# A change to a kernel

A Trainium2 kernel in raw Bass. Each change is traced through the code before it is run; then its result is given, and at the end why.

## The inputs

From the reference program:

~~~python
D_MODEL = 2048
BATCH = 1
SEQ = 256
DEPTH = 2
EXPAND = 2
D_INNER = EXPAND * D_MODEL
PLE_DIM = 256
N_MIXERS = 2
POOL_WINDOWS = (2, 4, 8, 16)
N_POOL_GROUPS = len(POOL_WINDOWS)
POOL_GROUP_DIM = D_INNER // N_POOL_GROUPS
LRU_HEADS = 16
LRU_BLOCK = D_INNER // LRU_HEADS
CONV_WIDTH = 4
LRU_C = 8.0
RMS_EPS = 1e-6
N_POOL_LAYERS = (DEPTH + 1) // 2
N_LRU_LAYERS = DEPTH // 2
MLA_HEADS = 8
MLA_NOPE = 128
MLA_ROPE = 64
MLA_QK = MLA_NOPE + MLA_ROPE
MLA_V = 128
MLA_Q_RANK = 512
MLA_KV_RANK = 512
MLA_WIDTH = MLA_HEADS * MLA_V
ROPE_THETA = 10000.0
Q_BLOCK = 128
SGU_GROUPS = 8
SGU_CHUNK = 128
SGU_WIDTH = 1024
SGU_GROUP_DIM = SGU_WIDTH // SGU_GROUPS
GLA_HEADS = 4
GLA_DK = 128
GLA_DV = 256
GLA_GATE_RANK = 16
GLA_TAU = 16.0
GLA_CHUNK = 128
GLA_WIDTH = GLA_HEADS * GLA_DV
N_BRANCH = 3
BRANCH_WIDTH = 1024
EPS = 1e-6
IN_COLS = sum(IN_SIZES)
IN_SPLITS = tuple(int(c) for c in np.cumsum(IN_SIZES)[:-1])
_drawn_inputs = setup_inputs
def setup_inputs(seed=0):
    out = dict(first_inputs(seed))
    for name, value in second_inputs(seed + 1).items():
        if name != "x":
            out[name + "_2"] = value
    return out
def setup_inputs(seed=0):
    import zlib
    import numpy as np
    out = dict(_drawn_inputs(seed))
    spreads = {}
    factors = {'conv_b': 3.203,
     'lru_ba': 8.0,
     'lru_bx': 8.0,
     'g_ple_in': 3.72,
     'norm_g_2': 8.0,
     'mla_cq_norm_2': 8.0,
     'mla_ckv_norm_2': 8.0,
     'mla_w_uq_2': 3.654,
     'mla_q_norm_2': 8.0,
     'mla_k_norm_2': 8.0,
     'sgu_v_norm_2': 8.0,
     'sgu_b_s_2': 8.0,
     'gla_w_a2_2': 5.455,
     'gla_b_a_2': 8.0,
     'gla_o_norm_2': 8.0}
    for name, (base, spread) in spreads.items():
        noise = np.random.default_rng([zlib.crc32(name.encode()), seed]).standard_normal(out[name].shape)
        drawn = base * np.exp(spread * noise) if base else spread * noise
        out[name] = __import__('jax').numpy.asarray(drawn.astype(out[name].dtype))
    for name, factor in factors.items():
        out[name] = (out[name] * factor).astype(out[name].dtype)
    return out
~~~

## The kernel

This version passes the check below. Parts that the changes do not touch are left out, as marked.

~~~python
from contextlib import ExitStack
import numpy as np
import concourse.bass as bass
from concourse import mybir
P = 128
HALF = P // 2
T = 256
D = 2048
DI = 4096
ND = D // P
NI = DI // P
PLE = 256
NP_ = PLE // P
UNIT_TILES = 8
# ... lines 15 to 29 left out
G_HEADS, G_DK, G_TAU, LEVELS = 4, 128, 16.0, 8
# ... lines 31 to 39 left out
class Product:
    def __init__(self, depth, operand):
        self.depth, self.operand = depth, operand
# ... lines 43 to 73 left out
class Side:
    def __init__(self, *works):
        self.works = [[w, next(w, None)] for w in works]
    def run(self, now):
        for w in self.works:
            while w[1] is not None and w[1] <= now:
                w[1] = next(w[0], None)
    def finished(self):
        return all(w[1] is None for w in self.works)
# ... lines 83 to 106 left out
def build(nc, weights, x_in, p_in, channels, inv_counts, tables, positions, w_a2, w_s, b_s, x_scratch,
          out):
    with ExitStack() as ctx:
        def sb(name, shape, dt=F32, into=ctx):
            return into.enter_context(nc.sbuf_tensor(name, shape, dt))
        def sem(name):
            return ctx.enter_context(nc.semaphore(name))
# ... lines 114 to 128 left out
        ones_col, eps_col, eps4_col, eps128_col = (power[:, 2:3], power[:, 3:4], power[:, 1:2],
# ... lines 130 to 153 left out
        latent = place("latent", 32, [P, 8, 2 * T], F32R)
        pos_int = place("pos_int", 96, [P, T], mybir.dt.int32)
        gqk, g_v = place("gqk", 0, [P, 8, T]), place("g_v", 8, [P, 2, 1024])
        g_x, g_e = place("g_x", 16, [P, 4, T]), place("g_e", 20, [P, 4, T])
        g_d = [place("g_d0", 16, [P, 4, T]), place("g_d1", 20, [P, 4, T])]
        b_cum, g_q = place("b_cum", 24, [P, 4, T]), place("g_q", 28, [P, 4, T])
        v_gla, wa2 = place("v_gla", 48, [P, 8, T]), place("wa2", 56, [P, 512])
        g_o, g_a = place("g_o", 96, [P, 8, T]), place("g_a", 104, [P, 3, P])
        g_sq, g_rstd = place("g_sq", 105.5, [P, 2, T]), place("g_rstd", 107.5, [P, T])
# ... lines 163 to 183 left out
        pm = ctx.enter_context(nc.psum_tensor("pm", [P, 3, 2 * T], F32))
# ... lines 185 to 207 left out
        gla_diff, gla_decay, gla_q, gla_k, gla_scores, gla_out, gla_sq, gla_normed = (
            sem("gla_diff"), sem("gla_decay"), sem("gla_q"), sem("gla_k"), sem("gla_scores"),
            sem("gla_out"), sem("gla_sq"), sem("gla_normed"))
# ... lines 211 to 222 left out
        def col(name, m, n=1):
            c = COLUMN[name]
            return chan[:, c + m:c + m + n]
        from_xs = lambda turn, k: xs[:, k, :]
        from_inner = lambda turn, k: inner[:, k, :]
        stages = []
        def stage(name, products, turns, signals, count=None, readers=None):
            s = Stage(name, products, turns, readers or "D" * len(products))
            s.layer = layer
            s.counts = {}
            s.signals, s.count = signals, count or turns * len(products)
            s.n_banks = LRU_BANKS if name == "lru" else BANKS
            stages.append(s)
        for layer in range(2):
# ... lines 237 to 241 left out
            else:
                stage("conv", [Product(ND, from_xs) for _ in range(4)], NI // 4, "q p")
                lru = []
                for h in range(4):
                    lru += [Product(2, lambda turn, k, h=h: inner[:, turn * 8 + 2 * h + k, :])
                            for _ in range(4)] + [Product(ND, from_xs) for _ in range(2)]
                stage("lru", lru, HEADS // 4, "t q p", count=NI,
                      readers="AAAADD" * 4)
            stage("squared", [Product(NI, from_inner) for _ in range(4)], ND // 4, "p", readers="AAAA")
            stage("plain", [Product(NP_, lambda turn, k: xs[:, ND - NP_ + k, :]) for _ in range(16)], 1, "",
                  readers="AAAD" * 4)
            stage("gate", [Product(ND, from_xs) for _ in range(4)], ND // 4, "t q p")
            stages[-1].counts = {"t": ND, "q": ND, "p": ND - 1}
# ... lines 255 to 262 stand in the diff
            stage("ukv", [Product(4, lambda turn, k: latent[:, 4 + k, :]) for _ in range(16)], 1, "")
            stage("zc", four(), 2, "t q p")
            stage("ub", four(), 2, "t q")
            stage("zb", four(), 2, "t q p")
            stage("za", four(), 2, "t q p")
# ... lines 268 to 297 left out
        for l in (2, 3):
            for which in ["enter", "cq", "ckv"] + [f"gla{h}" for h in range(G_HEADS)]:
                norms[l, which] = len(norms)
        ends = {(s.layer, s.name): s.end for s in stages}
        named = {(s.layer, s.name): s for s in stages}
        def at_unit(s, i, u):
# ... lines 304 to 309 stand in the diff
        def used_before(s, i, u):
            if u:
                return used(s, i, u - 1)
# ... lines 313 to 322 left out
        def read_end(s):
            return read_of(s, s.turns - 1, s.width - 1)
# ... lines 325 to 372 left out
        def _(pe):
            def products(s, i, ready, after, side):
                tile = 0
                for j, p in enumerate(s.products):
# ... lines 377 to 381 left out
                    while k < p.depth:
# ... lines 383 to 388 left out
                        for t in range(n):
                            if ready is not None:
                                ready(j, k + t)
                            w = slice((c + t) * P, (c + t + 1) * P)
                            x = p.operand(i, k + t)
# ... lines 394 to 399 stand in the diff
                            ins = nc.tensor.matmul(bank, w_lo[:, slot, w], p.operand(i, k + t)[:, 0:T],
# ... lines 401 to 408 stand in the diff
                wait(pe, root_ready, norms[l, which])
                for j, a in enumerate(source):
                    ins = nc.tensor.matmul(ms_bank[:, 0:T], mean_d[:, :], a,
                                           start=(j == 0), stop=(j == len(source) - 1))
                ins.then_inc(ms_ready, 1)
# ... lines 414 to 421 left out
            def fed_turn(s, f, which):
# ... lines 423 to 426 left out
                for u in range(s.units):
# ... lines 428 to 430 left out
                    for c, (k, j) in enumerate(tile_of):
                        if j == 0:
                            pe.wait_ge(xs_ready, f * ND + k + 1)
# ... lines 434 to 445 left out
            def turn_tiles(c, use, r, source):
                wait(pe, turn_read, (c * 3 + use) * 4 + r - 1)
                for t in range(4):
                    ins = nc.tensor.transpose(pm[:, r % 2, t * P:(t + 1) * P],
                                              source[:, t, (r // 2) * P:(r // 2 + 1) * P],
# ... lines 451 to 460 stand in the diff
                N = c * 2 * G_HEADS + n
                pe.wait_ge(gla_q, N + 1)
                pe.wait_ge(gla_k, N + 1)
                if n < 2:
                    pe.wait_ge(turn_read, c * 12 + 4)
                else:
                    pe.wait_ge(gla_scores_read, N - 1)
                for t in range(3 if half else 4):
                    m = 1 << (4 * half + t)
                    for chunk in range(2):
                        span = slice(chunk * P, (chunk + 1) * P)
                        second_half = g_q[:, t, span].rearrange("p (n b m) -> p n b m", b=2, m=m)[:, :, 1, :]
                        ins = nc.tensor.matmul(pm[:, half, t * P + chunk * HALF:t * P + (chunk + 1) * HALF],
                                               g_d[n % 2][:, t, span], second_half, start=True, stop=True)
                if half:
                    nc.tensor.matmul(pm[:, 1, 3 * P:4 * P], g_d[n % 2][:, 3, 0:P], g_q[:, 3, P:2 * P],
                                     start=True, stop=True)
                    wait(pe, gla_normed, c * G_HEADS + h)
                    for chunk in range(2):
                        span = slice(chunk * P, (chunk + 1) * P)
                        ins = nc.tensor.matmul(pm[:, 2, span], gqk[:, 4 + h, span], gqk[:, h, span],
                                               start=True, stop=True)
                ins.then_inc(gla_scores, 1)
            def gla_output(c, h):
                pe.wait_ge(gla_scores_read, c * 2 * G_HEADS + 2 * h + 2)
                for j in range(2):
                    v0, v1 = (g_v[:, b, h * T + j * P:h * T + (j + 1) * P] for b in range(2))
                    nc.tensor.matmul(pm[:, 2, j * T:j * T + P], v0, g_a[:, 0, :], start=True, stop=True)
                    nc.tensor.matmul(pm[:, 2, j * T + P:(j + 1) * T], v1, g_a[:, 1, :], start=True,
                                     stop=False)
                    ins = nc.tensor.matmul(pm[:, 2, j * T + P:(j + 1) * T], v0, g_a[:, 2, :],
# ... lines 492 to 498 stand in the diff
                wait(pe, att_done, c * A_HEADS)
                for h in range(G_HEADS):
                    ins = nc.tensor.matmul(pm[:, h // 2, (h % 2) * T:(h % 2 + 1) * T],
# ... lines 502 to 520 stand in the diff
                pe.wait_ge(pool_done, ends[c + 2, "vb"]["p"])
                pe.wait_ge(gla_scores_read, (c + 1) * 2 * G_HEADS)
                for tb in range(2):
                    ins = nc.tensor.matmul(pm[:, 0, tb:tb + 1], acc[:, tb * P:(tb + 1) * P],
                                           mean_d[:, 0:1], start=(tb == 0), stop=(tb == 1),
                                           skip_group_check=True)
                ins.then_inc(sgu_ms, 1)
                for r in range(4):
                    yield 52 + r
                    if r == 0:
                        pe.wait_ge(sgu_var, c + 1)
                    turn_tiles(c, 1, r, s_v[r % 2])
                for g in range(S_GROUPS):
                    q = c * S_GROUPS + g
                    yield 57 + 2 * (g // 2)
                    if g == 0:
                        pe.wait_ge(sgu_w, c + 1)
                        pe.wait_ge(turn_read, c * 12 + 8)
                    if g >= 2:
                        pe.wait_ge(sgu_read, q - 1)
                    for chunk in range(2):
                        ins = nc.tensor.matmul(pm[:, g % 2, chunk * P:(chunk + 1) * P],
                                               s_vt[:, chunk, g * P:(g + 1) * P], w_st[:, g, :],
                                               start=True, stop=True)
                    ins.then_inc(sgu_mix, 1)
            def attention_sums(c, r):
                pe.wait_ge(att_qsq, 4 * c + r + 1)
                half = r % 2
# ... lines 549 to 606 left out
            def attention(c):
                for r in range(4):
                    yield 59 + 2 * r
                    if r == 0:
                        pe.wait_ge(att_rsq, c + 1)
                        pe.wait_ge(gla_normed, (c + 1) * G_HEADS)
                    attention_sums(c, r)
                yield 66
                pe.wait_ge(sgu_read, (c + 1) * S_GROUPS)
                nc.tensor.matmul(pm[:, 0, 0:T], tab[:, TABLE["rep1"]], ka, start=True, stop=True)
                nc.tensor.matmul(pm[:, 0, T:2 * T], tab[:, TABLE["rep2"]], ka, start=True, stop=True)\
                    .then_inc(att_rep, 1)
                for r in range(4):
                    yield 69 + r
                    if r == 0:
                        pe.wait_ge(att_roped, c + 1)
                        pe.wait_ge(*read_end(named[c + 2, "ukv"]))
                    turn_tiles(c, 2, r, v_att[:, (r % 2) * 4:(r % 2) * 4 + 4, :])
                for r in range(2):
                    yield 74 + 2 * r
                    attention_spread(c, r)
                for h in range(A_HEADS + 2):
                    yield 79 + 3 * h
                    if h < A_HEADS:
                        attention_scores(c, h)
                    if h >= 2:
                        attention_output(c, h - 2)
                    if 1 <= h <= A_HEADS:
                        yield 80 + 3 * h
                        attention_turn(c, h - 1)
            side = None
            pe.wait_ge(consts_ready, 1)
            feeds = 0
            for n, s in enumerate(stages):
# ... lines 641 to 651 left out
                elif s.name == "plain":
# ... lines 653 to 655 left out
                    def out_square():
                        pe.wait_ge(pool_done, s.base["p"])
                        mean_square(l, "out", [acc[:, :]])
                    after = (3, out_square)
                elif s.name == "mix":
# ... lines 661 to 674 stand in the diff
                    products(s, i, None if i else ready, after, side)
                if s.name == "gate":
                    pe.wait_ge(pool_done, s.end["p"])
                    pe.wait_ge(sq_last, l + 1)
                    mean_square(l, "gate", [acc[:, :], val[:, 0, :]])
                if s.name == "mix":
                    assert side.finished()
                    side = None
        @block.scalar
        def _(sc):
# ... lines 685 to 735 left out
            def root(l, which, width=D, eps=eps_col):
                q = norms[l, which]
                sc.wait_ge(ms_ready, q + 1)
                wait(sc, rstd_ready, q)
                nc.scalar.activation(rms[:], ms_bank[:, 0:T], ACT.Sqrt, scale=D / width,
                                     bias=eps).then_inc(root_ready, 1)
# ... lines 742 to 745 left out
            def read_turned(c, use, r, dest, scale=None):
                sc.wait_ge(turned, (c * 3 + use) * 4 + r + 1)
                d = dest[:, r // 2, (r % 2) * 512:(r % 2 + 1) * 512]
                if scale is None:
                    ins = nc.scalar.activation(d, pm[:, r % 2, :], ACT.Copy)
                else:
# ... lines 752 to 760 stand in the diff
                sc.wait_ge(gla_diff, c * 2 * G_HEADS + n + 1)
# ... lines 762 to 791 stand in the diff
                sc.wait_ge(gla_scores, (c + 1) * 2 * G_HEADS)
                sc.dma_start(w_st[:], w_s[c]).then_inc(sgu_in, 16)
                sc.dma_start(b_st[:], b_s[c]).then_inc(sgu_in, 16)
                for r in range(4):
                    yield 53 + r
                    if r == 0:
                        sc.wait_ge(sgu_rstd, c + 1)
                    read_turned(c, 1, r, s_vt, s_rstd)
            def attention(c):
                for r in range(4):
                    yield 58 + 2 * r
                    if r == 0:
                        sc.wait_ge(*read_end(named[c + 2, "ukv"]))
                    wait(sc, att_qms, 4 * c + r)
                    source = (q_buf if r < 2 else k_buf)[:, 4 * (r % 2):4 * (r % 2) + 4, :]
                    nc.scalar.activation(q_sq[:, 0:4, :], source, ACT.Square).then_inc(att_qsq, 1)
# ... lines 808 to 814 left out
                for r in range(2):
                    yield 75 + 2 * r
                    sc.wait_ge(att_spread, 2 * c + r + 1)
                    for b in range(2):
                        at = 4 * r + 2 * b
                        nc.scalar.activation(k_rstd[:, at:at + 2, :].rearrange("p a b -> p (a b)"),
                                             pm[:, b, :], ACT.Copy, scale=float(D)).then_inc(att_krstd, 1)
                for h in range(A_HEADS + 2):
                    g = c * A_HEADS + h
                    if h >= 2:
                        yield 80 + 3 * h
                        sc.wait_ge(att_o, g - 1)
                        nc.scalar.activation(q_buf[:, h - 2, :], pm[:, 2, 0:T], ACT.Copy).then_inc(att_done, 1)
                    yield 81 + 3 * h
                    if 1 <= h <= A_HEADS:
                        sc.wait_ge(att_turned, g)
                        nc.scalar.activation(probs_t[:], pm[:, 1, 0:3 * P], ACT.Copy).then_inc(att_pt, 1)
# ... lines 832 to 846 left out
            side = None
            for n, s in enumerate(stages):
# ... lines 849 to 857 left out
                if s.name == "pooled":
                    nc.scalar.activation(tiny[:, 1, :], col("lru_L", 0, NI), ACT.Abs).then_inc(decay_e, 1)
# ... lines 860 to 862 left out
                    sc.wait_ge(res_ready, s.base["q"])
                    sc.dma_start(x_buf, x_scratch if l else x_in).then_inc(x_loaded, 16)
                    sc.dma_start(p_raw[:], p_in[l]).then_inc(p_loaded, 16)
# ... lines 866 to 875 stand in the diff
                    t = i * 4 + h
                    for j in range(4):
                        sc.wait_ge(pe_mark, product_end(s, i, 6 * h + j))
# ... lines 879 to 895 left out
                def turn(i):
                    for u in range(s.units):
# ... lines 898 to 953 left out
                        if s.name == "squared" and i == 1 and u == 3:
                            sc.wait_ge(p_loaded, 16 * (l + 1))
                            sc.wait_ge(pe_mark, s.mark0)
                            nc.scalar.activation(xs[:, ND - NP_:ND, 0:T], p_raw[:], ACT.Copy).then_inc(p_hi, 1)
                        if s.name == "plain" and u == 1:
                            root(l, "out")
# ... lines 960 to 966 stand in the diff
                                hi_tiles(5, "norm_g1", c)
                            if i < 3:
                                squares(5, i - 1)
                        if side is not None:
                            side.run(at_unit(s, i, u))
# ... lines 972 to 994 left out
                if s.name == "mix":
                    assert side.finished()
                    side = None
        @block.vector
        def _(ve):
# ... lines 1000 to 1009 left out
            def norm(l, which, dest):
                q = norms[l, which]
                ve.wait_ge(root_ready, q + 1)
                nc.vector.reciprocal(dest[:, 0:T], rms[:]).then_inc(rstd_ready, 1)
                ve.wait_ge(rstd_ready, q + 1)
            def update(f, chunk):
                k0, k1 = CHUNKS[chunk]
                o_ = o_buf[:, k0:k1, :]
                if f in (2, 4):
                    ve.wait_ge(scaled, (f // 2 - 1) * ND + k1)
# ... lines 1020 to 1022 left out
            def lows(f, gain, chunk):
                for k in range(*CHUNKS[chunk]):
                    ve.wait_ge(x_hi, f * ND + k + 1)
# ... lines 1026 to 1080 left out
            def rope_angles():
# ... lines 1082 to 1089 left out
                for part in TWO_PI:
                    link(nc.vector.scalar_tensor_tensor(out=ang, in0=n_, scalar=-part, in1=ang,
                                                        op0=ALU.mult, op1=ALU.add))
                pi = float(np.nextafter(np.float32(np.pi), np.float32(0)))
                link(nc.vector.tensor_scalar(ang, ang, pi, -pi, ALU.min, ALU.max))
                link(nc.vector.tensor_scalar(n_, ang, -1.0, None, ALU.mult))
                link(nc.vector.tensor_tensor(n_, ang, n_, ALU.max))
# ... lines 1097 to 1105 stand in the diff
                b_ = b_cum[:, h, :]
                for t in levels:
                    span = 2 << (4 * half + t)
                    by_span = b_.rearrange("p (n s) -> p n s", s=span)
                    mid = by_span[:, :, span // 2 - 1:span // 2]
                    ins = nc.vector.tensor_tensor(
                        g_d[n % 2][:, t, :].rearrange("p (n s) -> p n s", s=span), by_span,
                        mid.broadcast_to([P, T // span, span]), ALU.subtract)
                return ins
            def gla_select(c, n):
                h, half = divmod(n, 2)
                ve.wait_ge(gla_scores, c * 2 * G_HEADS + n + 1)
                if not half:
                    wait(ve, gla_out, c * G_HEADS + h)
                bits = lambda a: a.bitcast(mybir.dt.uint32)
                for t in range(3 if half else 4):
# ... lines 1122 to 1124 left out
                    ins = nc.vector.copy_predicated(
                        g_a[:, 0:2, :].rearrange("p c (n b m) -> p c n b m", b=2, m=m)[:, :, :, 1, :],
                        bits(mask.rearrange("p (n m) -> p n m", m=m))[:, None, :, :]
                        .broadcast_to([P, 2, HALF // m, m]),
                        pm[:, half, t * P:(t + 1) * P].rearrange("p (c n m) -> p c n m", c=2, m=m))
                    if half or t < 3:
                        link(ins)
                if half:
                    nc.vector.tensor_copy(g_a[:, 2, :], pm[:, 1, 3 * P:4 * P])
                    ins = nc.vector.copy_predicated(
                        g_a[:, 0:2, :], bits(tab[:, TABLE["ident"]])[:, None, :].broadcast_to([P, 2, P]),
# ... lines 1136 to 1155 stand in the diff
                        data1=g_x[:, h, :], initial=0.0, op0=ALU.mult, op1=ALU.add)
                link(ins)
# ... lines 1158 to 1180 stand in the diff
                                out=g_o[:, 2 * h + j, :], in0=pm[:, 2, j * T:(j + 1) * T],
                                scalar=col(f"o_g{c}", j), in1=g_rstd[:], op0=ALU.mult, op1=ALU.mult)
                        ins.then_inc(gla_normed, 1)
            def spatial_gate(c):
                yield 51
                ve.wait_ge(sgu_ms, c + 1)
                nc.vector.tensor_scalar(s_col, pm[:, 0, 0:2], D / 1024, 4 * EPS, ALU.mult, ALU.add)\
                    .then_inc(sgu_var, 1)
                yield 54
                ve.wait_ge(sgu_in, 32 * (c + 1))
                nc.vector.tensor_tensor(w_st[:], w_st[:], tab[:, None, TABLE["tri"]].broadcast_to(
                    [P, S_GROUPS, P]), ALU.mult).then_inc(sgu_w, 1)
                for g in range(S_GROUPS):
                    yield 58 + 2 * (g // 2)
                    ve.wait_ge(sgu_mix, c * S_GROUPS + g + 1)
                    nc.vector.scalar_tensor_tensor(
                        out=s_mix[:, g, :].rearrange("p (c t) -> p c t", t=P),
                        in0=pm[:, g % 2, 0:T].rearrange("p (c t) -> p c t", t=P),
                        scalar=col(f"v_g{c}", g), in1=b_st[:, g:g + 1, :].broadcast_to([P, 2, P]),
                        op0=ALU.mult, op1=ALU.add).then_inc(sgu_read, 1)
# ... lines 1201 to 1234 left out
            def attention(c):
                x1, x2 = q_buf[:, 8:12:2, :], q_buf[:, 9:12:2, :]
                yield 57
                ve.wait_ge(*read_end(named[c + 2, "ukv"]))
# ... lines 1239 to 1306 left out
            side = None
            for n, s in enumerate(stages):
# ... lines 1309 to 1311 left out
                if s.fed:
                    if s.name != "gate" and 0 < feeds < 5:
                        norm(feeds // 2 - 1, "gate", rstd_r)
# ... lines 1315 to 1321 stand in the diff
                        which = "ple" if s.name == "gate" else "enter"
                        norm(l, which, rstd_x)
                    m = i * s.width + j
                    if s.name == "conv" and m == ND:
# ... lines 1326 to 1329 left out
                    elif s.name == "window":
# ... lines 1331 to 1337 left out
                    elif s.name in ("silu", "gate", "za", "zc", "zb", "vb", "ub", "latent"):
                        if s.name in ("latent", "vb", "ub"):
                            wait(ve, pool_done if s.name == "latent" else inner_ready,
# ... lines 1341 to 1391 left out
                def second(i, j):
# ... lines 1393 to 1407 left out
                    elif s.name in ("silu", "za", "zc", "zb"):
# ... lines 1409 to 1412 left out
                        if s.name == "zc":
                            ve.wait_ge(gla_normed, (l - 2) * G_HEADS + m // 2 + 1)
# ... lines 1415 to 1493 left out
                def turn(i):
                    for u in range(s.units):
# ... lines 1496 to 1511 left out
                        if s.name == "squared" and i == 1 and u == 3:
                            ve.wait_ge(p_hi, l + 1)
                            for k in range(NP_):
                                x_ = xs[:, ND - NP_ + k, :]
                                nc.vector.tensor_tensor(x_[:, T:2 * T], p_raw[:, k, :], x_[:, 0:T].bitcast(F32),
                                                        ALU.subtract).then_inc(p_ready, 1)
                        if s.name == "plain" and u == 1:
                            ve.wait_ge(x_loaded, 16 * (l + 1))
                            norm(l, "out", rstd_r)
                            update(feeds, 0)
                            update(feeds, 1)
# ... lines 1523 to 1529 stand in the diff
                                lows(5, "norm_g1", c)
                        if side is not None:
                            side.run(at_unit(s, i, u))
# ... lines 1533 to 1544 left out
                if s.name == "mix":
                    assert side.finished()
                    side = None
        @block.gpsimd
        def _(gp):
            link = lambda ins: pool_chain.link(gp, ins)
            def split(dest, source):
                link(nc.gpsimd.tensor_copy(dest[:, 0:T], source))
                nc.gpsimd.tensor_tensor(dest[:, T:2 * T], source, dest[:, 0:T].bitcast(F32),
# ... lines 1554 to 1565 stand in the diff
                nc.gpsimd.tensor_tensor(s_rstd, s_col, power[:, 0:1].broadcast_to([P, 2]), ALU.pow)\
                    .then_inc(sgu_rstd, 1)
            def attention(c):
                for h in range(A_HEADS):
                    g, grp = c * A_HEADS + h, h // 4
                    yield 77 + 3 * h
                    gp.wait_ge(att_roped, c + 1)
                    if h >= 2:
                        gp.wait_ge(att_scores, g - 1)
                    at = TABLE["sel"].start + h % 4
                    nc.gpsimd.tensor_scalar(qm[h % 2], q_buf[:, 8 + 2 * grp:10 + 2 * grp, :],
                                            tab[:, at:at + 1], None, ALU.mult).then_inc(att_qm, 1)
            gp.wait_ge(consts_ready, 1)
            gp.wait_ge(counts_in, 16)
# ... lines 1580 to 1587 stand in the diff
                if s.name in ("squared", "gate", "latent", "vb"):
                    before_ = {"squared": "out", "gate": "gate", "latent": "cq"}
                    if s.name == "vb":
                        gp.wait_ge(ms_ready, norms[l, "cq"] + 1)
                    else:
                        wait(gp, ms_ready, norms[l, before_[s.name]])
                    wait(gp, sgu_ms, l - 2)
                    link(nc.gpsimd.memset(acc[:], 0.0))
                def post(i, j, group=None):
                    m = i * (4 if s.name == "mix" else s.width) + j
                    wait(gp, pool_done, m + s.base["p"])
                    if s.name == "window":
                        x_ = win[:, j % 4, :]
                        gp.wait_ge(*read_of(s, i, j))
                        wait(gp, tile_split, m - 3)
# ... lines 1603 to 1613 left out
                    elif s.name in ("silu", "za", "zc", "zb"):
                        gp.wait_ge(res_ready, m + (s.base["q"] + 1))
# ... lines 1616 to 1618 left out
                    elif s.name == "mix":
                        gp.wait_ge(res_ready, m + (s.base["q"] + 1))
                        split(merged[:, m, :], act[:, 2 + j % 2, :])
                    elif s.name == "latent":
                        gp.wait_ge(*read_of(s, i, j))
# ... lines 1624 to 1626 left out
                        gp.wait_ge(pool_done, m + (s.base["p"] + 1))
                    elif s.name == "conv":
                        gp.wait_ge(res_ready, m + (s.base["q"] + 1))
                        split(inner[:, m, :], wide[:, m, :])
                    elif s.name == "squared":
                        gp.wait_ge(*read_of(s, i, j))
                        nc.gpsimd.tensor_tensor(acc[:], acc[:], val[:, j, :], ALU.add).then_inc(pool_done, 1)
                        gp.wait_ge(pool_done, m + (s.base["p"] + 1))
                    elif s.name == "gate" and m < ND - 1:
                        gp.wait_ge(res_ready, m + (s.base["q"] + 1))
# ... lines 1637 to 1639 left out
                        gp.wait_ge(pool_done, m + (s.base["p"] + 1))
                def turn(i):
                    if s.name == "lru":
                        for h in range(4):
# ... lines 1644 to 1646 left out
                            gp.wait_ge(*read_of(s, i, 6 * h + 3))
# ... lines 1648 to 1651 left out
                            gp.wait_ge(lru_root, t + 1)
                            nc.gpsimd.tensor_tensor(b_, b_, gate_, ALU.mult).then_inc(lru_b, 1)
                            for j in range(2):
                                z = m + j
                                wait(gp, pool_done, z + s.base["p"])
                                gp.wait_ge(res_ready, z + (s.base["q"] + 1))
# ... lines 1658 to 1674 left out
                def gelu_inner(m):
                    v, a = val[:, m % 4, :], act[:, m % 4, :]
                    gp.wait_ge(*read_of(s, m // 4, m % 4))
                    wait(gp, res_ready, m + (s.base["q"] - 3))
# ... lines 1679 to 1681 left out
                def square_v(m):
                    gp.wait_ge(res_ready, m + (s.base["q"] + 1))
                    wait(gp, pool_done, m + s.base["p"])
# ... lines 1685 to 1702 left out
                if s.name == "mix":
                    assert side.finished()
                    side = None
# ... lines 1706 to 1708 left out
def tiles(w):
    k, n = w.shape
    return w.reshape(k // P, P, n // P, P).transpose(2, 0, 1, 3)
# ... lines 1712 to 1715 left out
def constant_tables():
# ... lines 1717 to 1719 left out
    for level in range(LEVELS - 1):
        half = i >> level
# ... lines 1722 to 1734 left out
def kernel(**inputs):
# ... lines 1736 to 1738 left out
    parts = []
    def first_by_rows(w):
        return [w[:4].transpose(1, 0, 2, 3), w[4:]]
    for l in range(2):
# ... lines 1743 to 1747 left out
        else:
            for h in range(HEADS):
                parts += [tiles(a["lru_wa"][0, h]), tiles(a["lru_wx"][0, h]), w_z[2 * h:2 * h + 2]]
        parts += [tiles(a["w_out"][l]), tiles(a["w_ple"][l])] + first_by_rows(tiles(a["w_ple_gate"][l]))
    sizes = (RANK, RANK, ROPE, 1024, 1024, 1024, 1024, 512, 512, 1024, 16, 1024, 3 * D)
    starts = np.cumsum((0,) + sizes)
    names = ("cq", "ckv", "kr", "za", "ub", "vb", "zb", "gq", "gk", "gv", "ar", "zc", "gate")
    part = {n: slice(starts[i], starts[i + 1]) for i, n in enumerate(names)}
    for l in range(2):
# ... lines 1757 to 1764 stand in the diff
            [w_q[:, :, :NOPE].reshape(RANK, -1)]
            + [w_q[:, g:g + 4, at:at + half].reshape(RANK, -1)
               for g in (0, 4) for at in (NOPE, NOPE + half)], 1)))
        w_kv = a["mla_w_ukv_2"][l].reshape(RANK, A_HEADS, 2 * P)
        parts.append(tiles(np.concatenate([w_kv[:, :, :P].reshape(RANK, -1),
                                           w_kv[:, :, P:].reshape(RANK, -1)], 1)))
        parts += [tiles(w[:, part[n]]) for n in ("zc", "ub", "zb", "za")]
        gates = tiles(w[:, part["gate"]]).reshape(3, ND, ND, P, P)
# ... lines 1773 to 1825 left out
~~~

## The check

Each version is built for the chip and then run in the instruction-level simulator with its race detector on. The run must end, and the outputs must be finite and agree with the reference within bounds. A version can fail by a data race, a semaphore race, a deadlock, NaN or inf, wrong values, a read of memory that it has not written, or a refusal by the build. The simulator fills memory that was never written with NaN and refuses most reads of bytes that still belong to an earlier tile.

## Change 1, to the kernel above

~~~diff
--- before.py
+++ after.py
@@ -255,8 +255,8 @@
         for layer in (2, 3):
             four = lambda: [Product(ND, from_xs) for _ in range(4)]
             stage("gqk", four(), 2, "")
+            stage("rope_k", [Product(ND, from_xs)], 1, "")
             stage("gv", four(), 2, "")
-            stage("rope_k", [Product(ND, from_xs)], 1, "")
             stage("latent", four(), 2, "t q p")
             stage("vb", four(), 2, "t q p")
             stage("uq", [Product(4, lambda turn, k: latent[:, k, :]) for _ in range(12)], 1, "")
@@ -304,6 +304,8 @@
             return s.unit0 + i * s.units + u - named[s.layer, "latent"].unit0
         def at_end(s, i, j):
             return at_unit(s, i, s.last_unit(i, j))
+        def scored_at(n):
+            return 4 + 6 * n
         block = ctx.enter_context(nc.Block())
         def used(s, i, u):
             return i * len(s.marks) + (s.mark0 + s.marks_to((u + 1) * UNIT_TILES))
@@ -394,6 +396,8 @@
                             nc.tensor.matmul(bank, w_hi[:, slot, w], x[:, 0:T], start=(k + t == 0), stop=False)
                             nc.tensor.matmul(bank, w_hi[:, slot, w], x[:, T:2 * T], start=False, stop=False)
                         if c == 0:
+                            if side is not None:
+                                side.run(at_unit(s, i, u) - 1)
                             pe.wait_ge(lo_done, unit)
                         for t in range(n):
                             w = slice((c + t) * P, (c + t + 1) * P)
@@ -401,8 +405,6 @@
                                                    start=False, stop=(k + t == p.depth - 1))
                         ins.then_inc(pe_mark, 1)
                         k += n
-                        if side is not None and c + n == UNIT_TILES:
-                            side.run(at_unit(s, i, u))
                     if after is not None and j == after[0]:
                         after[1]()
             def mean_square(l, which, source):
@@ -451,10 +453,10 @@
                                               tab[:, TABLE["ident"]])
                 ins.then_inc(turned, 1)
             def latent_norms(c):
-                yield 17
+                yield 16
                 pe.wait_ge(pool_done, ends[c + 2, "latent"]["p"])
                 mean_square(c + 2, "cq", [acc[:, :]])
-                yield 19
+                yield 18
                 mean_square(c + 2, "ckv", [acc_kv[:, :]])
             def gla_scored(c, n):
                 h, half = divmod(n, 2)
@@ -492,7 +494,7 @@
                                            start=False, stop=True)
                 ins.then_inc(gla_out, 1)
             def gla(c):
-                yield 0
+                yield -16
                 pe.wait_ge(small_in, 16 * (c + 1))
                 pe.wait_ge(tables_in, 16)
                 pe.wait_ge(*read_end(named[c + 2, "rope_k"]))
@@ -502,19 +504,20 @@
                                            wa2[:, h * P:(h + 1) * P], ka, start=True, stop=True)
                 ins.then_inc(gla_logit, 1)
                 for r in range(4):
-                    yield 2 + r
+                    yield r
                     if r == 0:
                         pe.wait_ge(gla_arg, c + 1)
+                        pe.wait_ge(*read_end(named[c + 2, "gv"]))
                     turn_tiles(c, 0, r, v_gla[:, (r % 2) * 4:(r % 2) * 4 + 4, :])
                 for n in range(2 * G_HEADS + 1):
                     if n >= 2 and n % 2 == 0:
-                        yield 10 + 5 * n
+                        yield scored_at(n) - 2
                         gla_output(c, n // 2 - 1)
-                        yield 12 + 5 * n
+                        yield max(scored_at(n), 20)
                         pe.wait_ge(gla_sq, c * G_HEADS + n // 2)
                         mean_square(c + 2, f"gla{n // 2 - 1}", [g_sq[:, 0, :], g_sq[:, 1, :]])
                     if n < 2 * G_HEADS:
-                        yield 12 + 5 * n
+                        yield scored_at(n)
                         gla_scored(c, n)
             def spatial_gate(c):
                 yield 50
@@ -661,14 +664,12 @@
                     def ready(j, k):
                         if j in (1, 3, 5) and k == 0:
                             pe.wait_ge(pool_done, ends[l, ("zc", "zb", "za")[j // 2]]["p"])
-                elif s.name == "latent":
+                elif s.name == "gv":
                     side = Side(latent_norms(l - 2), gla(l - 2), spatial_gate(l - 2), attention(l - 2))
                 if s.name == "lru":
                     pe.wait_ge(pool_done, s.base["p"])
                 if s.name in ("uq", "ukv"):
                     pe.wait_ge(res_ready, ends[l, "latent"]["q"])
-                if s.name == "gv":
-                    pe.wait_ge(*read_end(stages[n - 1]))
                 for i in range(1 if s.fed else 0, s.turns):
                     if s.name == "pooled":
                         pe.wait_ge(tile_split, i * 8 + 8)
@@ -752,9 +753,9 @@
                     ins = nc.scalar.activation(d, pm[:, r % 2, :], ACT.Copy, scale=scale[:, r // 2:r // 2 + 1])
                 ins.then_inc(turn_read, 1)
             def latent_norms(c):
-                yield 18
+                yield 17
                 root(c + 2, "cq", RANK)
-                yield 20
+                yield 19
                 root(c + 2, "ckv", RANK)
             def gla_decays(c, n):
                 d = g_d[n % 2]
@@ -762,30 +763,28 @@
                 act_chain.link(sc, nc.scalar.activation(d, d, ACT.Abs))
                 nc.scalar.activation(d, d, ACT.Exp, scale=-1.0).then_inc(gla_decay, 1)
             def gla(c):
-                yield 2
+                yield -14
                 sc.wait_ge(gla_arg, c + 1)
                 act_chain.link(sc, nc.scalar.activation(g_e, g_x, ACT.Abs))
-                yield 3
+                yield -13
                 act_chain.link(sc, nc.scalar.activation(g_e, g_e, ACT.Exp, scale=-1.0))
-                read_turned(c, 0, 0, g_v)
-                yield 4
+                yield -12
                 nc.scalar.activation(g_e, g_e, ACT.Ln, bias=ones_col).then_inc(gla_exp, 1)
-                read_turned(c, 0, 1, g_v)
-                yield 5
-                read_turned(c, 0, 2, g_v)
-                yield 6
-                read_turned(c, 0, 3, g_v)
                 for n in range(2 * G_HEADS + 1):
                     if n < 2 * G_HEADS:
-                        yield 9 + 5 * n
+                        yield scored_at(n) - 4
                         gla_decays(c, n)
+                    if n == 0:
+                        for r in range(4):
+                            yield 1 + r
+                            read_turned(c, 0, r, g_v)
                     if n >= 2 and n % 2 == 0:
                         h = n // 2 - 1
-                        yield 11 + 5 * n
+                        yield scored_at(n) - 1
                         sc.wait_ge(gla_out, c * G_HEADS + h + 1)
                         nc.scalar.activation(g_sq.rearrange("p a b -> p (a b)"), pm[:, 2, :],
                                              ACT.Square).then_inc(gla_sq, 1)
-                        yield 13 + 5 * n
+                        yield max(scored_at(n) + 1, 21)
                         root(c + 2, f"gla{h}", 2 * P, eps128_col)
             def spatial_gate(c):
                 yield 49
@@ -866,10 +865,10 @@
                 if s.name == "gqk" and l == 2:
                     sc.dma_start(tab[:], tables).then_inc(tables_in, 16)
                     sc.dma_start(pos_int[:], positions).then_inc(pos_ready, 16)
-                if s.name == "rope_k":
+                if s.name == "gqk":
                     sc.wait_ge(pe_mark, s.mark0)
                     sc.dma_start(wa2[:], w_a2[l - 2]).then_inc(small_in, 16)
-                if s.name == "latent":
+                if s.name == "gv":
                     side = Side(latent_norms(l - 2), gla(l - 2), spatial_gate(l - 2), attention(l - 2))
                 def head(i, h):
                     m = i * 8 + 2 * h
@@ -960,7 +959,7 @@
                         if s.name == "plain" and u == 3:
                             hi_tiles(feeds, f"g_ple_in{l}", 0)
                             hi_tiles(feeds, f"g_ple_in{l}", 1)
-                        if s.name == "gv" and l == 2 and i == 0 and u == 4:
+                        if s.name == "gv" and l == 2 and i == 1 and u == 4:
                             rope_tables()
                         if s.name == "wo" and l == 2 and i and u == 3:
                             for c in ((0, 1), (2,), (3,))[i - 1]:
@@ -1097,9 +1096,9 @@
                 nc.vector.tensor_scalar(n_, n_, -1.0, float(np.pi / 2), ALU.mult, ALU.add)\
                     .then_inc(rope_arg, 1)
             def latent_norms(c):
-                yield 19
+                yield 18
                 norm(c + 2, "cq", rstd_r)
-                yield 21
+                yield 20
                 norm(c + 2, "ckv", rstd_kv)
             def gla_difference(c, n, levels):
                 h, half = divmod(n, 2)
@@ -1136,20 +1135,20 @@
                         pm[:, 2, 0:T].rearrange("p (c t) -> p c t", c=2))
                 ins.then_inc(gla_scores_read, 1)
             def gla(c):
-                yield 1
+                yield -15
                 ve.wait_ge(gla_logit, c + 1)
                 for h in range(G_HEADS):
                     ins = nc.vector.tensor_scalar(g_x[:, h, :], pm[:, h // 2, (h % 2) * T:(h % 2 + 1) * T],
                                                   col(f"b_a{c}", h), None, ALU.add)
                 ins.then_inc(gla_arg, 1)
-                yield 5
+                yield -11
                 x_, e_ = flat(g_x), flat(g_e)
                 nc.vector.memset(g_a[:], 0.0)
                 ve.wait_ge(gla_exp, c + 1)
                 link(nc.vector.tensor_scalar(x_, x_, 0.0, 1.0 / G_TAU, ALU.min, ALU.mult))
                 link(nc.vector.scalar_tensor_tensor(out=x_, in0=e_, scalar=-1.0 / G_TAU, in1=x_,
                                                     op0=ALU.mult, op1=ALU.add))
-                yield 6
+                yield -10
                 for h in range(G_HEADS):
                     ins = nc.vector.tensor_tensor_scan(
                         out=b_cum[:, h, :], data0=power[:, 2:3].broadcast_to([P, T]),
@@ -1158,23 +1157,23 @@
                 halves = 2 * G_HEADS
                 for n in range(halves + 2):
                     if n < halves:
-                        yield 7 + 5 * n
+                        yield scored_at(n) - 7
                         gla_difference(c, n, (0, 1))
-                        yield 8 + 5 * n
+                        yield scored_at(n) - 6
                         gla_difference(c, n, (2, 3)).then_inc(gla_diff, 1)
                     if 1 <= n <= halves:
-                        yield 9 + 5 * n
+                        yield scored_at(n) - 4
                         gla_select(c, n - 1)
                     if n < halves:
                         h = n // 2
-                        yield 10 + 5 * n
+                        yield scored_at(n) - 3
                         ve.wait_ge(gla_decay, c * halves + n + 1)
                         nc.vector.tensor_tensor(g_q[:], g_d[n % 2][:],
                                                 gqk[:, h:h + 1, :].broadcast_to([P, 4, T]), ALU.mult)\
                             .then_inc(gla_q, 1)
                     if n >= 3 and n % 2:
                         h = (n - 3) // 2
-                        yield min(11 + 5 * n, 54)
+                        yield 22 if h == 0 else min(scored_at(n) - 1, 54)
                         norm(c + 2, f"gla{h}", g_rstd)
                         for j in range(2):
                             ins = nc.vector.scalar_tensor_tensor(
@@ -1315,7 +1314,7 @@
                     fed_turn(s, feeds, f"g_pre{l}" if l < 2 and s.name != "gate" else f"g_ple_in{l}" if l < 2 else
                              f"norm_g{l - 2}")
                     feeds += 1
-                if s.name == "latent":
+                if s.name == "gv":
                     side = Side(latent_norms(l - 2), gla(l - 2), spatial_gate(l - 2), attention(l - 2))
                 def first(i, j):
                     if s.name in ("window", "conv", "gqk", "gate") and i == j == 0:
@@ -1523,7 +1522,7 @@
                         if s.name == "plain" and u == 3:
                             lows(feeds, f"g_ple_in{l}", 0)
                             lows(feeds, f"g_ple_in{l}", 1)
-                        if s.name == "gv" and l == 2 and i == 0 and u == 2:
+                        if s.name == "gv" and l == 2 and i == 1 and u == 2:
                             rope_angles()
                         if s.name == "wo" and l == 2 and i and u == 4:
                             for c in ((0, 1), (2,), (3,))[i - 1]:
@@ -1554,12 +1553,17 @@
                                         ALU.subtract).then_inc(pool_done, 1)
             def gla(c):
                 for n in range(2 * G_HEADS):
-                    yield 10 + 5 * n
-                    gp.wait_ge(gla_q, c * 2 * G_HEADS + n + 1)
-                    d = g_d[n % 2]
-                    nc.gpsimd.tensor_tensor(
-                        d, d, gqk[:, 4 + n // 2:5 + n // 2, :].broadcast_to([P, 4, T]), ALU.mult)\
-                        .then_inc(gla_k, 1)
+                    yield scored_at(n) - 3
+                    gp.wait_ge(gla_decay, c * 2 * G_HEADS + n + 1)
+                    h, half = divmod(n, 2)
+                    for t in range(4):
+                        m = 1 << (4 * half + t)
+                        key, decay_ = (a.rearrange("p (n b m) -> p n b m", b=2, m=m)[:, :, 0, :]
+                                       for a in (gqk[:, 4 + h, :], g_d[n % 2][:, t, :]))
+                        if t == 0:
+                            gp.wait_ge(gla_q, c * 2 * G_HEADS + n + 1)
+                        ins = nc.gpsimd.tensor_tensor(decay_, decay_, key, ALU.mult)
+                    ins.then_inc(gla_k, 1)
             def spatial_gate(c):
                 yield 51
                 gp.wait_ge(sgu_var, c + 1)
@@ -1580,8 +1584,9 @@
             side = None
             for n, s in enumerate(stages):
                 l = s.layer
+                if s.name == "gv":
+                    side = Side(gla(l - 2), spatial_gate(l - 2), attention(l - 2))
                 if s.name == "latent":
-                    side = Side(gla(l - 2), spatial_gate(l - 2), attention(l - 2))
                     if l == 2:
                         gp.wait_ge(rope_done, 2)
                     link(nc.gpsimd.memset(acc_kv[:], 0.0))
@@ -1757,8 +1762,7 @@
         w = a["w_in_2"][l]
         kr_ar = np.concatenate([w[:, part["kr"]], w[:, part["ar"]], np.zeros((D, 48), np.float32)], 1)
         parts += first_by_rows(tiles(np.concatenate([w[:, part["gq"]], w[:, part["gk"]]], 1)))
-        parts.append(tiles(w[:, part["gv"]]))
-        parts += [tiles(kr_ar)] + [tiles(w[:, part[n]]) for n in ("cq", "ckv", "vb")]
+        parts += [tiles(kr_ar)] + [tiles(w[:, part[n]]) for n in ("gv", "cq", "ckv", "vb")]
         w_q = a["mla_w_uq_2"][l].reshape(RANK, A_HEADS, QK)
         half = ROPE // 2
         parts.append(tiles(np.concatenate(
~~~

### Trace

1. Hunks in order.
 - Stages: `rope_k` moves ahead of `gv`.
 - New `scored_at(n)` = 4 + 6n.
 - PE: `side.run` moves from the end of unit u to the `c == 0` point of a unit, with argument `at_unit - 1`, before `wait_ge(lo_done, unit)`.
 - PE `latent_norms` go to 16 and 18 (semaphores `ms_ready`, `root_ready`).
 - PE `gla`: start -16, turns at r, a new wait on `gv`'s read end, new slots for output, `mean_square` and scores (pm banks 0 to 2, `ms_bank`).
 - PE: the side is created at `gv`; the `gv` wait on the previous stage is removed.
 - ScalarE: norms at 17 and 19; `gla` rescheduled; the `wa2` DMA (arena 56) is issued at `gqk`; side at `gv`; `rope_tables` at turn 1.
 - VectorE: norms at 18 and 20; `gla` rescheduled (`g_x`, `g_e`, `g_d`, `b_cum`, `g_q`, `g_a`); side at `gv`; `rope_angles` at turn 1.
 - GpSimd: four half-width key products in place of one; side at `gv`.
 - Host: weight order follows the stages.

2. Stage order against weights. Stages are gqk, rope_k, gv, latent, vb; the weights are gq|gk, `kr_ar`, gv, cq, ckv, vb. `kr_ar` has 64+16+48 = 128 columns, one product. The orders agree.

3. Unit numbers, from `at_unit` relative to `latent`: gv has 2 turns of 4 products of 16 tiles, so 16 units, -16 to -1. latent is 0 to 15 and vb is 16 to 31. The PE run with argument `at_unit - 1` calls -17 first, then -16 in unit 1 of gv. The last PE yield is 79 + 27 = 106. With uq 6 units, ukv 8 and zc, ub, zb, za 16 each, mix begins at 110, so the PE side work is exhausted before `assert side.finished()`.

4. GpSimd products. For half 1, t = 3, m = 128: n = 1, b = 2, so columns 0 to 127 are multiplied, and the matmul reads `g_d[n % 2][:, 3, 0:P]`. That matches. For smaller m the b = 1 columns of `g_d` hold only exp(-|x|), finite and at most 1; they give rows whose keys lie in second halves. Queries are second halves too, so a level pairs first-half keys with them; the mask lines are left out. Is VectorE still reading `g_d` when GpSimd writes it? `gp.wait_ge(gla_q, ...)` stands before the first write. The increment sits on the last of four instructions; by the Trainium skill's GPSIMD engine reference each core finishes its share of one instruction before the next, and completion needs every core, so all four are done. No fault there.

5. Start of `gla`. PE at -16 waits for `small_in` and the read end of `rope_k`, then writes the logits. VectorE at -15 waits `gla_logit`; ScalarE at -14 and -13 does Abs and Exp, at -12 Ln with `gla_exp`; VectorE at -11 waits `gla_exp`, at -10 scans. Each wait points to an earlier slot. The transposes read `v_gla` after the new wait on `gv`'s read end. The former tenant of arena 56 and the rope scratch are in omitted lines, so nothing is concluded about them.

6. Head 0 by hand for c = 0, per engine, with the Side rule `while w[1] is not None and w[1] <= now`.
 - PE: scored(0) at 4, scored(1) at 10, output(0) at 14, then `yield max(scored_at(n), 20)` = 20 with `mean_square` gla0; scored(2) yields 16 but can only follow, so it runs at 20.
 - ScalarE: decays(0) at 0, decays(1) at 6, decays(2) at 12, square at 13, then `yield max(scored_at(n) + 1, 21)` = 21 with `root` gla0. Only then does n = 3 reach `yield scored_at(n) - 4` = 18 and decays(3). So decays(3) is issued after root gla0.
 - VectorE, n = 3: differences at 15 and 16, select(2) at 18, `g_q`(3) at 19, norm gla0 at 22. Its other generator has norm cq at 18 and norm ckv at 20.

7. Can select(2) at 18 be met by PE scored(2) at 20? scored(2) follows mean_square gla0, which waits `root_ready` for root ckv. Root ckv (ScalarE, 19) waits `rstd_ready` for norm cq, and norm cq at 18 comes first in the works order, so that chain is free. PE also needs the `lo_done` units up to 20, and how far VectorE splits ahead is in omitted lines. This step stays open, but the next does not depend on it.

8. Can `g_q`(3) at 19 be met? It runs `ve.wait_ge(gla_decay, c * halves + n + 1)`, value 4 for c = 0. `gla_decays` gives one increment per call, so the fourth comes from decays(3). By step 6, decays(3) stands on ScalarE behind `root(c + 2, "gla0", ...)`. That root runs `wait(sc, rstd_ready, q)` with q = `norms[2, "gla0"]`. The list is enter, cq, ckv, gla0, so reaching q takes the increment of norm ckv. Only VectorE's `norm(c + 2, "ckv", rstd_kv)` gives it, and it is yielded at 20.

9. Could VectorE issue norm ckv before `g_q`(3)? VectorE calls `side.run(at_unit(s, i, u))` for each u of vb, whose units 18, 19 and 20 are separate calls. At now = 19 the gla generator fires its slot 19 while the norms generator holds 20. Works order does not help, since 20 > 19. VectorE stops at 19, its queue does not pass a wait, and norm ckv is never issued.

10. The cycle: VectorE `g_q`(3) waits for decays(3); decays(3) is behind root gla0 on ScalarE; root gla0 waits for `rstd_ready` from norm ckv; norm ckv is behind `g_q`(3) on VectorE. Before the change, decays(3) was at 24 and `g_q`(3) at 25, with norm ckv at 21, so the cycle was not there.

11. Later heads: for n = 4 the PE square sum and scored(4) both fall at 28, root gla1 at 29 and decays(5) at 30, VectorE select(4) at 30 and `g_q`(5) at 31. The norm for gla0 at 22 precedes them. The clamps 20 and 21 bind only at n = 2.

12. Weighing: the cycle of step 10 uses printed waits only and holds on every schedule in layer 2, whatever the split lead. The rope scratch and the `wa2` region are only unseen possibilities. The forecast is a hang during `vb` of layer 2, at VectorE's wait for the fourth `gla_decay`, or at select(2) one unit earlier if the split lead is short.

Verdict before the run: it deadlocks (chance of passing: 3 in 100).

### Result

The version deadlocked.

~~~text
DeadlockException: Deadlock detected!
simulate(): machine quiescent with 12 timeline(s) still parked — deadlock:
  Core 0: DVE waits for ACT, ACT waits for DVE.
  Core 0: DVE is stuck at I-42129 (TensorTensor, kernel.py:1171): gla_decay (Sem156) is 3 and must be >= 4. ACT I-36758 (Activation, kernel.py:764) would add 1, but comes 3 instructions after I-36754, where ACT is stuck; 12 more instructions would add to it.
  Core 0: ACT is stuck at I-36754 (Activation, kernel.py:741): rstd_ready (Sem131) is 10 and must be >= 11. DVE I-42133 (Reciprocal, kernel.py:1012) would add 1, but comes 2 instructions after I-42129, where DVE is stuck; 11 more instructions would add to it.
  Core 0: PL is stuck at I-46757 (EventSemaphore, just before kernel.py:1565): gla_decay (Sem156) is 3 and must be >= 4. ACT I-36758 (Activation, kernel.py:764) would add 1, but 
~~~

## Trying a fix

Step 10 found this cycle. DVE wants `gla_decay` 4, from decays(3). ACT stands before it at root gla0: `rstd_ready` is 10 and must be 11, which norm ckv behind DVE's wait supplies. ScalarE must issue decays(3) before that root; this leaves VectorE's slots untouched.

~~~diff
--- before.py
+++ after.py
@@ -772,5 +772,5 @@
                 nc.scalar.activation(g_e, g_e, ACT.Ln, bias=ones_col).then_inc(gla_exp, 1)
                 for n in range(2 * G_HEADS + 1):
-                    if n < 2 * G_HEADS:
+                    if n < 2 * G_HEADS and n != 3:
                         yield scored_at(n) - 4
                         gla_decays(c, n)
@@ -785,4 +785,7 @@
                         nc.scalar.activation(g_sq.rearrange("p a b -> p (a b)"), pm[:, 2, :],
                                              ACT.Square).then_inc(gla_sq, 1)
+                        if n == 2:
+                            yield scored_at(3) - 4
+                            gla_decays(c, 3)
                         yield max(scored_at(n) + 1, 21)
                         root(c + 2, f"gla{h}", 2 * P, eps128_col)
~~~

ScalarE now issues decays(3) at 18, after VectorE's difference at 16, and root gla0 at 21. VectorE passes `g_q` at 19 and reaches norm ckv at 20. Each half still has one decay, in order. The run already passed select(2), so the split lead sufficed there. The main risk is a fault hidden behind the deadlock, likely an arena conflict in left-out lines at the start of layer 3. Chance of passing: 72 in 100.

The patched version passed the check.

The pass confirms that the cycle is gone and that nothing behind it fails the check; it says nothing of a chip, where the patched version was not run. The patch cures the fault: decays(3) is issued at slot 18, which its own `yield` names. The try's "must" is too strict: by the printed waits, norm ckv issued ahead of `g_q`(3) on VectorE would also break this cycle; that order was not run. The forecast's arena conflict was a guess at left-out lines and did not show. PE's clamp still puts scored(2) at 20, behind select(2) at 18, and leans on the split lead.

## Why change 1 failed

The deciding rule is from the code: a generator resumes in order, so a later `yield` with a smaller slot cannot run before a clamped one. With the Trainium skill's strict FIFO queues for ScalarE and VectorE, neither engine passes its wait. Before the change the decays also stood behind the root, but norm ckv (21) came before the root (23) and `g_q` (25). The skill's hang guide lists unsatisfiable waits, so a chip would hang too.

The trace in hindsight. The cause is the right one; steps 8 to 10 decided it, with the slot lists of step 6. A number in step 6 is false: "square at 13". `scored_at(2) - 1` is 15; the cycle does not depend on it. Step 7's open doubt is settled: VectorE got past select(2) and stopped at the later multiply, so the alternative stop named in step 12 did not occur. The rope scratch and `wa2` region of step 5 rested on left-out lines; the patched version leaves the `wa2` DMA where change 1 put it and passes.

To carry over. When slots of an interleaved side schedule are compressed and one is clamped with `max`, list each engine's real issue order, including later work in the same generator that the clamp delays, and check every wait between engines against it.
